# A change to a kernel

A Trainium2 kernel in raw Bass. Each change is traced through the code before it is run; then its result is given, and at the end why.

## The inputs

From the reference program:

~~~python
D_MODEL = 1024
BATCH = 1
SEQ = 256
DEPTH = 2
HEAD_DIM = 64
NSA_HEADS = 6
NSA_KV_GROUPS = 2
NSA_REP = NSA_HEADS // NSA_KV_GROUPS
N_BRANCH = 3
CMP_LEN = 32
CMP_STRIDE = 16
CMP_HIDDEN = 2 * HEAD_DIM
SEL_BLOCK = 64
SEL_TOP_N = 16
WINDOW = 512
NSA_Q_BLOCK = 32
MLA_HEADS = 5
MLA_Q_RANK = 256
MLA_KV_RANK = 128
MLA_NOPE_DIM = 64
MLA_ROPE_DIM = 32
MLA_V_DIM = 64
ATTN_Q_BLOCK = 128
RET_HEADS = 5
RET_CHUNK = 128
ROPE_THETA = 500000.0
PARTIAL_ROPE_DIM = HEAD_DIM // 4
RET_THETA = 10000.0
D_FF = 4 * D_MODEL
NORM_EPS = 1e-6
NEG_INF = -1e30
FORCE_SCORE = 1e9
NSA_Q_W = NSA_HEADS * HEAD_DIM
NSA_KV_W = NSA_KV_GROUPS * HEAD_DIM
NSA_GATE_W = NSA_HEADS * N_BRANCH
MLA_OUT_W = MLA_HEADS * MLA_V_DIM
RET_W = RET_HEADS * HEAD_DIM
MIX_WIDTH = NSA_Q_W + MLA_OUT_W + RET_W
IN_SIZES = (NSA_Q_W, NSA_KV_W, NSA_KV_W, NSA_KV_W, NSA_KV_W, NSA_KV_W, NSA_KV_W, NSA_GATE_W,
            MLA_Q_RANK, MLA_KV_RANK, MLA_ROPE_DIM, RET_W, RET_W, RET_W, RET_W)
CTX_LEN = 256
def setup_inputs(seed=0):
    out = dict(first_inputs(seed))
    for name, value in second_inputs(seed + 1).items():
        if name != "x":
            out[name + "_2"] = value
    return out
def setup_inputs(seed=0):
    import zlib
    import numpy as np
    out = dict(_drawn_inputs(seed))
    spreads = {}
    factors = {'ln1_gain': 2.784,
     'cmp_pos_k': 8.0,
     'mla_q_norm': 8.0,
     'mla_kv_norm': 8.0,
     'ret_gn_gain': 6.633,
     'final_gain': 2.807,
     'ctx_2': 3.464,
     'ab_b_ada_2': 8.0,
     'ab_norm_g_2': 8.0,
     'ab_conv_b_2': 8.0,
     'ab_ln_g_2': 8.0,
     'ab_ln_b_2': 8.0,
     'ab_q_norm_g_2': 8.0,
     'ab_k_norm_g_2': 8.0,
     'cd_b_ada_2': 8.0,
     'cd_norm_g_2': 7.008,
     'cd_rpb_2': 8.0}
    for name, (base, spread) in spreads.items():
        noise = np.random.default_rng([zlib.crc32(name.encode()), seed]).standard_normal(out[name].shape)
        drawn = base * np.exp(spread * noise) if base else spread * noise
        out[name] = __import__('jax').numpy.asarray(drawn.astype(out[name].dtype))
    for name, factor in factors.items():
        out[name] = (out[name] * factor).astype(out[name].dtype)
    return out
~~~

## The kernel

This version passes the check below. Parts that the changes do not touch are left out, as marked.

~~~python
from contextlib import ExitStack, contextmanager
import numpy as np
import concourse.bass as bass
from concourse import mybir
F32 = mybir.dt.float32
F32R = mybir.dt.float32r
I32 = mybir.dt.int32
ALU = mybir.AluOpType
ACT = mybir.ActivationFunctionType
AX = mybir.AxisListType
P = 128
D = 1024
KC = D // P
SEQ = 256
TT = SEQ // P
DEPTH = 2
DFF = 4 * D
# ... lines 18 to 23 stand in the diff
PART = SLAB // 4
PARTS = 3
ROW_RSTD = 56
AHEAD = 2
BANK = 512
NSA_H, NSA_G, NSA_R = 6, 2, 3
MLA_H, MLA_NOPE, MLA_PE, MLA_QK = 5, 64, 32, 96
RET_H = 5
Q0, KCMP0, KSLC0, KWIN0 = 0, 384, 512, 640
# ... lines 33 to 37 left out
NSA_PAIRS = ((0, 3), (1, 4), (2, 5))
N_CMP = (SEQ - 32) // 16 + 1
# ... lines 40 to 42 left out
AB_VAL0, AB_GATE0, AB_Q0, AB_K0, AB_V0, AB_Z0, AB_N = 0, 512, 1024, 1536, 1664, 1792, 2816
B_HEADS, B_KV = 8, 2
# ... lines 45 to 47 left out
CD_F0, CD_Q0, CD_K0, CD_V0, CD_Z0, CD_N = 0, 512, 1024, 1536, 2048, 3072
D_HEADS, C_GROUPS = 8, 4
GRID_W, ROWS, N_DR, N_DC = 64, 4, 7, 31
# ... lines 51 to 56 left out
COL_GROUPS, GROUP_COLS = 4, 32
# ... lines 58 to 65 left out
        self.engine, self.done, self.n = engine, done, 0
# ... lines 67 to 92 left out
def build_program(nc, dram, out):
    plan, first, first_part = slab_plan()
    with ExitStack() as ctx:
        def sbuf(name, shape, dt=F32):
            return ctx.enter_context(nc.sbuf_tensor(name, shape, dt))
# ... lines 98 to 101 left out
        ident = sbuf("ident", [P, P])
# ... lines 103 to 114 left out
        col_mask = sbuf("col_mask", [P, GRID_W])
        onehot = sbuf("onehot", [N_DC, 2 * GRID_W - 1])
        rpb = sbuf("rpb", [N_DC, 2, D_HEADS * N_DR])
        banks = ctx.enter_context(nc.psum_tensor("banks", [P, 8, BANK], F32))
# ... lines 119 to 125 left out
        padded = ctx.enter_context(nc.semaphore("padded"))
# ... lines 127 to 172 left out
        def multiply(dst, left, right, first_one, last_one, shares_bank=False):
# ... lines 174 to 178 left out
        def adapt_products(pe, layer, s, bank, signal=True):
# ... lines 180 to 205 left out
        def stage(*names):
            n_stages[0] += 1
            sems = [nc.alloc_semaphore(f"{n}_{n_stages[0]}") for n in names]
            yield sems
            nc.clear_and_free_semaphores(sems)
            nc.all_engine_barrier()
        def accumulate(dst, pairs):
            n = len(pairs)
            for i, (lhsT, rhs) in enumerate(pairs):
                mm = nc.tensor.matmul(dst, lhsT, rhs, start=(i == 0), stop=(i == n - 1))
            return mm
# ... lines 217 to 329 left out
                def _(sp):
                    load_behind(sp, key, n_slabs)
                @block.gpsimd
                def _(pool):
                    norm["gpsimd"](pool)
                @block.tensor
                def _(pe):
                    norm["tensor"](pe)
                    for s in range(n_slabs):
                        if s >= 2:
                            pe.wait_ge(evacuated, s - 1)
                        multiply_slab(pe, key, s, hidden, widths[s], tiles_of[s], norm)
# ... lines 342 to 357 left out
                def _(dve):
                    norm["vector"](dve)
                    for q in range(4 * n_slabs):
                        split_own(split_lo, dve, key, q)
                    split_ahead(split_lo, dve, key)
        def multiply_slab(pe, key, s, hidden, width, tiles, norm=None):
            hi, lo = hidden
            for q in range(4):
# ... lines 366 to 370 left out
                for kk in range(2):
                    k = 2 * q + kk
                    for t in tiles:
                        cols = slice(t * P, (t + 1) * P)
                        mm = multiply(banks[:, 4 * (s % 2) + t, 0:width], (hi[:, k, cols], lo[:, k, cols]),
                                      (wh[:, kk, 0:width], wl[:, kk, 0:width]), k == 0, k == KC - 1)
# ... lines 377 to 389 stand in the diff
                        if g >= 8:
                            pe.wait_ge((copied0, copied1)[g % 2], (g - 8) // 2 + 1)
                        for j, src in enumerate(blocks):
                            w = src.shape[-1]
                            mm = nc.tensor.transpose(banks[0:w, g % 8, j * P:(j + 1) * P], src, ident[:])
# ... lines 395 to 402 stand in the diff
                            for copy in copies:
                                last = copy(nc.vector, banks[:, g % 8, :])
# ... lines 405 to 412 stand in the diff
                            for copy in copies:
                                last = copy(nc.scalar, banks[:, g % 8, :])
                            last.then_inc(copied1, 1)
        def copy_out(engine, dst, src, scale=None, bias=None):
# ... lines 417 to 423 left out
        def out_project(key, turned_y, tiles, gates=None):
            with stage("gated") as (gated,), nc.Block() as block:
                @block.sync
                def _(sp):
                    load_behind(sp, key, 2)
                @block.tensor
                def _(pe):
                    for s in range(2):
                        multiply_slab(pe, key, s, turned_y, BANK, tiles)
                @block.scalar
                def _(act):
                    for q in range(8):
                        split_own(split_hi, act, key, q)
                    split_ahead(split_hi, act, key)
                @block.vector
                def _(dve):
                    def add_products(s):
                        cols = slice(s * BANK, (s + 1) * BANK)
                        products_done(dve, key, s)
                        if gates is not None:
                            for t in tiles:
                                nc.vector.tensor_tensor(mixed[:, t, cols], banks[:, 4 * s + t, :],
                                                        gates[t // 2][:, cols], ALU.mult).then_inc(gated, 1)
# ... lines 447 to 457 left out
                    add_products(1)
# ... lines 459 to 465 stand in the diff
                       "turned_copied", "values_ready", "weighed", "dve_step", "aside_step") as (
# ... lines 467 to 470 left out
                def _(pe):
# ... lines 472 to 485 stand in the diff
                            pe.wait_ge(turned_copied, i - 1)
                        for c in range(units[i]["width"] // P):
                            mm = nc.tensor.transpose(banks[:, T + i % 2, c * P:(c + 1) * P],
                                                     probs[:, i % 3, c * P:(c + 1) * P], ident[:])
# ... lines 490 to 504 stand in the diff
# ... lines 505 to 507 left out
                def _(dve):
                    noted = [0]
                    def note(instruction):
                        noted[0] += 1
                        instruction.then_inc(dve_step, 1)
                        return noted[0]
# ... lines 514 to 561 stand in the diff
# ... lines 562 to 564 left out
                def _(act):
                    def exponential(i):
                        act.wait_ge(max_ready, i + 1)
                        if i >= 3:
# ... lines 569 to 578 stand in the diff
# ... lines 579 to 582 left out
                        nc.scalar.copy(probsT[:, i % 2, 0:w], banks[:, T + i % 2, 0:w]).then_inc(turned_copied, 1)
# ... lines 584 to 590 left out
        def rope_steps(dve, step, v, cos, sin, half, temps):
            T, H = v.shape[1], v.shape[2]
# ... lines 593 to 606 left out
        def first_block():
# ... lines 608 to 614 stand in the diff
                gn_gain = sb("gn_gain", [P, RET_H * HD])
                cosT, sinT = sb("cosT", [P, TT, ROPE_N]), sb("sinT", [P, TT, ROPE_N])
                nmax, total, inverse = (sb(n, [P, 6, 2]) for n in ("nmax", "total", "inverse"))
                k2 = sb("k2", [P, 2, NSA_G, P])
                flat = sb("flat", [P, 2, CMP_LP, GROUP_COLS])
                kcT, vc = sb("kcT", [P, N_CMP]), sb("vc", [N_CMP, NSA_G, HD])
                branch = sb("branch", [P, 2, TT * 18])
# ... lines 622 to 629 stand in the diff
                    latents = sb2("latents", [P, 3, SEQ])
# ... lines 631 to 641 stand in the diff
# ... lines 642 to 649 left out
                    units = []
# ... lines 651 to 662 stand in the diff
                            causal, plain_weigh(NSA_H * HD + h * HD, (0, 1))))
# ... lines 664 to 671 left out
                with nc.Block() as block:
                    @block.sync
                    def _(sp):
                        for t in range(TT):
                            sp.dma_start(x[:, t, :], dram["x"][:, t, :]).then_inc(x_here, 16)
                        sp.dma_start(ident[:], dram["ident"]).then_inc(tables_here, 16)
                        sp.dma_start(feats[:], dram["feats"]).then_inc(tables_here, 16)
                    @block.gpsimd
                    def _(pool):
                        nc.gpsimd.memset(minus_half[:], -0.5)
                        nc.gpsimd.memset(flat[:], 0.0)
                        nc.gpsimd.memset(cond_pad, 0.0).then_inc(padded, 1)
# ... lines 684 to 692 left out
                def find_angles(dve, step, angles_ready):
# ... lines 694 to 714 left out
# ... lines 715 to 726 stand in the diff
                    ln1, ln2, qn, kvn = f[:, 0:8], f[:, 8:16], f[:, 16:18], f[:, 18:19]
# ... lines 728 to 745 left out
        def scope(layer):
# ... lines 747 to 755 stand in the diff
                return nc.vector.scalar_tensor_tensor(out=here, in0=product, scalar=inverse, in1=here,
                                                      op0=ALU.mult, op1=ALU.add)
            return weigh
        def plain_weigh(column, tiles):
            def weigh(r, product, inverse):
                return nc.vector.tensor_scalar(mixed[:, tiles[r], column:column + HD], product, inverse, None, ALU.mult)
            return weigh
        def project_and_prepare(layer, hidden, widths, proj, four, cosT, sinT, gn_gain, branch, find_angles,
# ... lines 764 to 766 left out
            with stage("evacuated", "dve_step", "pool_step", "sums_ready", "rstd_ready", "tanh_ready", "gain_here",
# ... lines 768 to 780 left out
                def _(pe):
                    norm["tensor"](pe)
                    for s in range(n_slabs):
                        if s >= 2:
                            pe.wait_ge(evacuated, s - 1)
                        multiply_slab(pe, key, s, hidden, widths[s], (0, 1), norm)
# ... lines 787 to 820 left out
                def _(dve):
# ... lines 822 to 861 left out
# ... lines 862 to 886 stand in the diff
                                              bank[0:HD, :].rearrange("p (b s) -> p b s", b=2))]))
# ... lines 888 to 894 left out
            def latent(dst, c0, scale):
                return lambda engine, bank: copy_out(engine, dst, bank[:, c0:c0 + SEQ], scale)
# ... lines 897 to 903 stand in the diff
# ... lines 904 to 909 left out
            with stage("dve_step", "flat_ready", "partial_ready", "hidden_ready", "inner_ready", "tanh_ready",
# ... lines 911 to 914 left out
                def _(sp):
                    for i in range(first["cmp_k", layer], first["adapt1", layer]):
                        load_half(sp, i + SLOTS)
# ... lines 918 to 958 left out
                def _(dve):
# ... lines 960 to 990 left out
# ... lines 991 to 997 stand in the diff
                        keep_adapted(dve, layer, 0, 7)
                @block.scalar
                def _(act):
                    nc.scalar.activation(scratch_ret(), proj[:, 0:TT, RG0:RG0 + RET_H * HD], ACT.Tanh,
                                         scale=0.5).then_inc(ret_tanh_ready, 1)
# ... lines 1003 to 1014 left out
                    nc.scalar.activation(tanh, inner, ACT.Tanh, scale=float(np.sqrt(2 / np.pi))).then_inc(tanh_ready, 1)
# ... lines 1016 to 1037 left out
                def _(sp):
                    load_behind(sp, ("adapt1", layer), 2)
# ... lines 1040 to 1111 left out
                def _(sp):
                    load_behind(sp, ("adapt3", layer), 3)
                @block.scalar
                def _(act):
                    if layer == 0:
                        for s, bank in ((3, 7), (4, 0), (5, 1)):
                            keep_adapted(act, layer, s, bank)
# ... lines 1119 to 1164 left out
                def _(pool):
                    step = InOrder(pool, pool_step)
                    pool.wait_ge(sums_ready, 1)
                    step(nc.gpsimd.tensor_scalar(rstd[:, 0:N], sums[:, 16:16 + N], 1.0 / HD, EPS, ALU.mult, ALU.add))
                    nc.gpsimd.tensor_tensor(rstd[:, 0:N], rstd[:, 0:N], minus_half[:, 0:N], ALU.pow).then_inc(rstd_ready, 1)
# ... lines 1170 to 1183 left out
                def _(act):
                    for g in range(n_groups):
                        act.wait_ge(turned, g + 1)
                        nc.scalar.copy(hi[:, g * per:(g + 1) * per, 0:T * P],
                                       banks[:, g, :].rearrange("p (k s) -> p k s", k=per)).then_inc(high_ready, 1)
# ... lines 1189 to 1206 left out
                def _(sp):
                    if layer == DEPTH - 1:
                        load_const(sp, x[:, TT:2 * TT, :], dram["ctx"])
                    load_behind(sp, key, 2 * FFN_GROUPS)
                    sp.wait_ge(loaded, n_loaded[0])
                @block.gpsimd
                def _(pool):
                    norm["gpsimd"](pool)
# ... lines 1215 to 1296 left out
                def _(pe):
                    if not store:
                        turn_conditions(pe, turned)
# ... lines 1300 to 1308 left out
                def _(act):
                    nc.scalar.activation(mixed[:, 1, :], x[:, 1, :], ACT.Square,
                                         accum_out=sums[:, 1:2]).then_inc(squares_summed, 1)
# ... lines 1312 to 1329 left out
        def second_block():
            with ExitStack() as local:
                def sb(name, shape, dt=F32):
                    return local.enter_context(nc.sbuf_tensor(name, shape, dt))
# ... lines 1334 to 1338 left out
                with scope("ab") as sb2:
# ... lines 1340 to 1344 left out
                    with scope("ab") as sb3:
                        hidden = [sb3(n, [P, KC, 2 * SEQ], F32R) for n in ("h_hi", "h_lo")]
                        project_and_convolve("ab_in", hidden, proj, uT, conv_w, conv_b, head_gains, axial,
# ... lines 1348 to 1372 stand in the diff
                               lambda done: convolution_taps(uT, conv_w, conv_b, TAPS_WITH_SLABS, None, done, None))
# ... lines 1374 to 1380 left out
                with scope("cd") as sb2:
                    proj = sb2("proj", [P, 4, CD_N])
                    with scope("cd") as sb3:
                        hidden = [sb3(n, [P, KC, 2 * SEQ], F32R) for n in ("h_hi", "h_lo")]
# ... lines 1385 to 1391 stand in the diff
                    def bias_of(t, h, n=1):
                        i = t * D_HEADS + h
                        c0 = (CD_F0, CD_Z0)[i // 8] + (i % 4) * SEQ
                        return proj[:, 2 + i // 4 % 2, c0:c0 + n * SEQ]
                    with scope("cd_fourier") as sb3:
                        fgT = sb3("fgT", [P, C_GROUPS, SEQ])
# ... lines 1398 to 1407 stand in the diff
                                               bank.rearrange("p (k s) -> p k s", k=2))]))
# ... lines 1409 to 1424 stand in the diff
                with scope("cd_out") as sb2:
# ... lines 1426 to 1428 left out
        def turn_conditions(pe, turned):
# ... lines 1430 to 1432 left out
            mm.then_inc(turned, 1)
        def add_biases(dve, turned, ada_ready):
            dve.wait_ge(turned, 1)
# ... lines 1436 to 1473 left out
        def project_and_convolve(key, hidden, proj, uT, conv_w, conv_b, head_gains, axial,
# ... lines 1475 to 1479 left out
            H = B_HEADS + B_KV
            HEADS_A_PART = 8
            with stage("evacuated", "tanh_ready", "glu_ready", "glu_turned", "uT_ready", "zeroed", "tap_done",
# ... lines 1483 to 1498 left out
                def _(pool):
# ... lines 1500 to 1502 left out
                    pool.wait_ge(sums_ready, 4 * H)
# ... lines 1504 to 1510 stand in the diff
                    for s in range(n_slabs):
# ... lines 1512 to 1523 left out
                def _(act):
                    norm["scalar"](act)
                    def copy_products(s):
                        products_done(act, key, s)
                        for t in tiles:
                            nc.scalar.copy(proj[:, t, s * BANK:s * BANK + widths[s]],
                                           banks[:, 4 * (s % 2) + t, 0:widths[s]]).then_inc(evacuated, 1)
                            if s == 1:
                                act.wait_ge(evacuated, 4 + t + 1)
                                nc.scalar.activation(mixed[:, t, 0:BANK], proj[:, t, AB_GATE0:AB_GATE0 + BANK],
                                                     ACT.Tanh, scale=0.5).then_inc(tanh_ready, 1)
# ... lines 1535 to 1572 left out
        def prepare_axial_heads(proj, gains, axial, flat):
            H = B_HEADS + B_KV
# ... lines 1575 to 1579 left out
                def _(pe):
                    spread_gates(pe, 0, 2, rows_ready)
# ... lines 1582 to 1593 left out
                def _(act):
                    copy_gates(act, 2, rows_ready)
                @block.vector
                def _(dve):
                    step = InOrder(dve, dve_step)
                    scale_heads(nc.vector, step, slice(0, 2))
                    rope(dve, step, qk[:, 0:TT, :, :], axial[:, 0, :, :], axial[:, 1, :, :], HD // 2, temps)
                @block.gpsimd
                def _(pool):
                    scale_heads(nc.gpsimd, InOrder(pool, pool_step), slice(2, 4))
# ... lines 1604 to 1611 left out
                def _(sp):
                    sp.dma_start(ln_rows[:], dram["rows"][:, 0:2 * BANK].broadcast_to([P, 2 * BANK])
                                 ).then_inc(rows_here, 16)
# ... lines 1615 to 1679 left out
                def _(act):
                    for t in range(T):
                        nc.scalar.activation(tanh_z[:, t, :], proj[:, t, z0:z0 + D], ACT.Tanh,
                                             scale=0.5).then_inc(tanh_ready, 1)
                    copy_gates(act, 1, rows_ready)
                @block.tensor
                def _(pe):
                    spread_gates(pe, 1, 1, rows_ready)
# ... lines 1688 to 1705 left out
                def _(sp):
                    for dst, name in ((wf, "w_fourier"), (dft_c, "dft_c"), (dft_t, "dft_t")):
                        sp.dma_start(dst[:], dram[name]).then_inc(tables_here, 16)
# ... lines 1709 to 1745 left out
                def _(act):
                    for b in range(C_GROUPS // 2):
                        act.wait_ge(tokens_ready, 2 * b + 2)
                        nc.scalar.copy(frT[:, 2 * b:2 * b + 2, :],
                                       banks[:, 4 + b, :].rearrange("p (g s) -> p g s", g=2)).then_inc(tokens_copied, 1)
# ... lines 1751 to 1758 left out
        def add_window(dve, bias_of, half, bank0):
            table = banks[:, bank0:bank0 + 4, 0:8 * 56].rearrange("p b (j h r) -> p r h b j", j=8, h=D_HEADS)
            b = slice(4 * half, 4 * half + 4)
            mask = col_mask[:].rearrange("p (b j) -> p b j", j=8)[:, b, :].unsqueeze(1).broadcast_to([P, 4, 4, 8])
            for t in range(TT):
# ... lines 1764 to 1771 stand in the diff
# ... lines 1772 to 1786 left out
    cols = [c for pair in NSA_PAIRS for h in pair for c in range(h * HD, (h + 1) * HD)]
# ... lines 1788 to 1823 left out
    t["col_mask"] = np.tile(np.where(ok, 0.0, NEG), (2, 1))
# ... lines 1825 to 1827 left out
    cols = list(range(AB_Q0))
# ... lines 1829 to 1831 left out
    for kv in range(B_KV):
# ... lines 1833 to 1886 left out
~~~

## The check

Each version is built for the chip and then run in the instruction-level simulator with its race detector on. The run must end, and the outputs must be finite and agree with the reference within bounds. A version can fail by a data race, a semaphore race, a deadlock, NaN or inf, wrong values, a read of memory that it has not written, or a refusal by the build. The simulator fills memory that was never written with NaN and refuses most reads of bytes that still belong to an earlier tile. The race detector takes semaphore waits and drains, with what follows from them, as order. Queue order serves between TensorE's matmuls and transposes, except in the row-tile case below; on another engine it does not order a compute instruction's write after an earlier compute instruction's read, whatever the distance. It also counts as data races, when nothing orders them, two engines on one PSUM bank and 32-partition quadrant, reads included; two matmuls from different row tiles of one tiling mode into one bank and quadrant; and two Pool instructions in which different Q7 cores both read or both write the same 16 partitions, the cores being counted from each operand's start partition. A wait on an engine's compute instruction covers its earlier compute instructions. Most reads of SBUF or PSUM bytes last written under another tensor's name are refused, padding included.

## Change 1, to the kernel above

~~~diff
--- before.py
+++ after.py
@@ -18,6 +18,7 @@
 HD = 64
 EPS = 1e-6
 NEG = -1e30
+FAR = 3e38
 SLAB = 4096
 HALF = SLAB // 2
 SLOTS = 5
@@ -377,13 +378,8 @@
                 mm.then_inc(part_used, 1)
         def products_done(engine, key, s):
             engine.wait_ge(part_used, first_part[key] + 4 * (s + 1))
-        def transpose_groups(groups, padded=None):
-            with stage("turned", "copied0", "copied1", "cleared") as (turned, copied0, copied1, cleared), \
-                    nc.Block() as block:
-                @block.gpsimd
-                def _(pool):
-                    if padded is not None:
-                        nc.gpsimd.memset(padded[:], 0.0).then_inc(cleared, 1)
+        def transpose_groups(groups):
+            with stage("turned", "copied0", "copied1") as (turned, copied0, copied1), nc.Block() as block:
                 @block.tensor
                 def _(pe):
                     for g, (blocks, _) in enumerate(groups):
@@ -395,8 +391,6 @@
                         mm.then_inc(turned, 1)
                 @block.vector
                 def _(dve):
-                    if padded is not None:
-                        dve.wait_ge(cleared, 1)
                     for g, (_, copies) in enumerate(groups):
                         if g % 2 == 0:
                             dve.wait_ge(turned, g + 1)
@@ -405,8 +399,6 @@
                             last.then_inc(copied0, 1)
                 @block.scalar
                 def _(act):
-                    if padded is not None:
-                        act.wait_ge(cleared, 1)
                     for g, (_, copies) in enumerate(groups):
                         if g % 2 == 1:
                             act.wait_ge(turned, g + 1)
@@ -459,7 +451,7 @@
         def attend(units, buffers, aside=None):
             probs, probsT, nmax, total, inverse = buffers
             n_units = len(units)
-            S, T, O = 0, 3, 5
+            S, T, O = 0, 4, 6
             TURN, VALUES, WEIGH = 2, 4, 5
             SUMS = 6
             with stage("scores_ready", "max_ready", "probs_ready", "probs_turned",
@@ -472,14 +464,14 @@
                     def scores(i):
                         if i >= 3:
                             pe.wait_ge(probs_ready, i - 2)
-                        causal = units[i].get("causal")
-                        if causal is not None:
-                            nc.tensor.matmul(banks[:, S + i % 3, 0:3 * P], causal[0], causal[1], start=True, stop=False,
-                                             skip_group_check=True)
-                        for qT, kT, c0, n, _ in units[i]["rows"]:
-                            mm = nc.tensor.matmul(banks[:, S + i % 3, c0:c0 + n], qT, kT, start=causal is None,
-                                                  stop=True, skip_group_check=causal is not None)
-                        mm.then_inc(scores_ready, 1)
+                        pair = range(i, min(i + 2, n_units))
+                        n_rows = len(units[i]["rows"])
+                        for r in range(n_rows):
+                            for u in pair:
+                                qT, kT, c0, n, _, _ = units[u]["rows"][r]
+                                mm = nc.tensor.matmul(banks[:, S + u % 4, c0:c0 + n], qT, kT, start=True, stop=True)
+                                if r == n_rows - 1:
+                                    mm.then_inc(scores_ready, 1)
                     def turn(i):
                         pe.wait_ge(probs_ready, i + 1)
                         if i >= 2:
@@ -490,15 +482,15 @@
                         mm.then_inc(probs_turned, 1)
                     def values(i):
                         pe.wait_ge(turned_copied, i + 1)
-                        if i >= 3:
-                            pe.wait_ge(weighed, i - 2)
-                        for r, (_, _, c0, n, vs) in enumerate(units[i]["rows"]):
-                            mm = accumulate(banks[:, O + i % 3, r * HD:(r + 1) * HD],
+                        if i >= 2:
+                            pe.wait_ge(weighed, i - 1)
+                        for r, (_, _, c0, n, vs, _) in enumerate(units[i]["rows"]):
+                            mm = accumulate(banks[:, O + i % 2, r * HD:(r + 1) * HD],
                                             [(probsT[:, i % 2, c0 + c * P:c0 + (c + 1) * P], v)
                                              for c, v in enumerate(vs)])
                         mm.then_inc(values_ready, 1)
                     for i in range(n_units + VALUES):
-                        if i < n_units:
+                        if i < n_units and i % 2 == 0:
                             scores(i)
                         if TURN <= i < n_units + TURN:
                             turn(i - TURN)
@@ -514,48 +506,43 @@
                     def step_both(i, w):
                         unit = units[i] if i < n_units else None
                         done = units[w] if w >= 0 else None
-                        src = banks[:, S + i % 3, :]
-                        masked = None
+                        gates = None if done is None else done.get("gates")
+                        src = banks[:, S + i % 4, :]
                         if unit is not None:
                             dve.wait_ge(scores_ready, i + 1)
-                            if unit["mask"] is not None:
-                                m = src[:, 0:unit["mask"].free_size()]
-                                masked = note(nc.vector.scalar_tensor_tensor(
-                                    out=m, in0=m, scalar=unit["scale"], in1=unit["mask"], op0=ALU.mult, op1=ALU.add))
                         if done is not None:
                             R = len(done["rows"])
+                            here = inverse[:, w % 3, 0:R]
                             dve.wait_ge(probs_ready, w + 1)
-                            inverted = note(nc.vector.reciprocal(inverse[:, w % 3, 0:R], total[:, w % SUMS, 0:R]))
+                            inverted = note(nc.vector.reciprocal(here, total[:, w % SUMS, 0:R]))
                         if unit is not None:
-                            if masked:
-                                dve.wait_ge(dve_step, masked)
-                            if done is not None and done.get("gates") is not None:
-                                row_max(i, unit, src, 0)
-                                dve.wait_ge(dve_step, inverted)
-                                for r in range(R):
-                                    here = inverse[:, w % 3, r:r + 1]
-                                    inverted = note(nc.vector.tensor_tensor(here, here, done["gates"][r], ALU.mult))
-                                last = row_max(i, unit, src, 1)
-                            else:
-                                for r in range(len(unit["rows"])):
-                                    last = row_max(i, unit, src, r)
+                            last = row_max(i, unit, src, 0)
+                        if gates is not None:
+                            dve.wait_ge(dve_step, inverted)
+                            inverted = note(nc.vector.tensor_tensor(here, here, gates, ALU.mult))
+                        if unit is not None:
+                            for r in range(1, len(unit["rows"])):
+                                last = row_max(i, unit, src, r)
                             last.then_inc(max_ready, 1)
-                        elif done is not None and done.get("gates") is not None:
-                            dve.wait_ge(dve_step, inverted)
-                            for r in range(R):
-                                here = inverse[:, w % 3, r:r + 1]
-                                inverted = note(nc.vector.tensor_tensor(here, here, done["gates"][r], ALU.mult))
                         if done is not None:
                             dve.wait_ge(dve_step, inverted)
                             dve.wait_ge(values_ready, w + 1)
                             for r in range(R):
-                                last = done["weigh"](r, banks[:, O + w % 3, r * HD:(r + 1) * HD],
+                                last = done["weigh"](r, banks[:, O + w % 2, r * HD:(r + 1) * HD],
                                                      inverse[:, w % 3, r:r + 1])
                             last.then_inc(weighed, 1)
                     def row_max(i, unit, src, r):
-                        _, _, c0, n, _ = unit["rows"][r]
-                        return nc.vector.tensor_reduce(nmax[:, i % 3, r:r + 1], src[:, c0:c0 + n], AX.X, ALU.max,
-                                                       negate=True)
+                        _, _, c0, n, _, mask = unit["rows"][r]
+                        least = nmax[:, i % 3, r:r + 1]
+                        if mask is None:
+                            return nc.vector.tensor_reduce(least, src[:, c0:c0 + n], AX.X, ALU.min)
+                        m, so_far = mask.free_size(), FAR
+                        if m < n:
+                            so_far = nmax[:, i % 3, r + 1:r + 2]
+                            dve.wait_ge(dve_step, note(nc.vector.tensor_reduce(so_far, src[:, c0 + m:c0 + n], AX.X,
+                                                                               ALU.min)))
+                        here = src[:, c0:c0 + m]
+                        return nc.vector.tensor_tensor_reduce(here, here, mask, 1.0, so_far, ALU.add, ALU.min, least)
                     more = iter(()) if aside is None else aside(aside_step)
                     for i in range(n_units + WEIGH):
                         step_both(i, i - WEIGH)
@@ -569,10 +556,10 @@
                             act.wait_ge(probs_turned, i - 2)
                         if i >= SUMS:
                             act.wait_ge(weighed, i - SUMS + 1)
-                        src = banks[:, S + i % 3, :]
-                        for r, (_, _, c0, n, _) in enumerate(units[i]["rows"]):
+                        src = banks[:, S + i % 4, :]
+                        for r, (_, _, c0, n, _, _) in enumerate(units[i]["rows"]):
                             last = nc.scalar.activation(probs[:, i % 3, c0:c0 + n], src[:, c0:c0 + n], ACT.Exp,
-                                                        bias=nmax[:, i % 3, r:r + 1],
+                                                        scale=-1.0, bias=nmax[:, i % 3, r:r + 1],
                                                         accum_out=total[:, i % SUMS, r:r + 1])
                         last.then_inc(probs_ready, 1)
                     def copy_turned(i):
@@ -608,7 +595,7 @@
             with ExitStack() as local:
                 def sb(name, shape, dt=F32):
                     return local.enter_context(nc.sbuf_tensor(name, shape, dt))
-                causal = (sb("causal_ident", [P, P], F32R)[:], sb("causal_mask", [P, 3 * P], F32R)[:])
+                causal = sb("causal_mask", [P, 3 * P])[:]
                 cmp_add = sb("cmp_add", [P, TT * 16])
                 cmp_keep = sb("cmp_keep", [P, TT * 16])
                 feats = sb("feats", [P, DEPTH, 51])
@@ -622,8 +609,7 @@
                 decay = sb("decay", [P, RET_H, 3 * P])
                 scratch = mixed[:, 2:4, :].rearrange("p a b -> p (a b)")
                 def mixers(layer, sb2, proj, qn, kvn, pos_of):
-                    fT = sb2("fT", [P, 9, SEQ])
-                    k_padded = sb2("k_padded", [P, 2, NSA_G, SEQ])
+                    fT = sb2("fT", [P, 11, SEQ])
                     mqT, mkT = (sb2(n, [MLA_QK, MLA_H, SEQ]) for n in ("mqT", "mkT"))
                     mla_q, mla_k = (sb2(n, [P, TT, MLA_H * MLA_QK]) for n in ("mla_q", "mla_k"))
                     mla_v = sb2("mla_v", [P, TT, MLA_H * HD])
@@ -631,11 +617,11 @@
                     probs, probsT = sb2("probs", [P, 3, 3 * P]), sb2("probsT", [P, 2, 3 * P])
                     four = sb2("four", [P, 4, 640])
                     temps = [four[:, i, :] for i in range(4)]
-                    transpose_heads(proj, fT, k_padded, k2, latents, qn, kvn)
+                    transpose_heads(proj, fT, k2, latents, qn, kvn)
                     small_products(layer, proj, latents, k2, flat, pos_of, kcT, vc, mla_q, mla_k, mla_v,
                                    cosT, sinT, four)
                     groups = []
-                    for src, dst, scale in ((mla_q, mqT, MLA_QK ** -0.5), (mla_k, mkT, None)):
+                    for src, dst, scale in ((mla_q, mqT, -MLA_QK ** -0.5), (mla_k, mkT, None)):
                         for h0 in range(0, MLA_H, 2):
                             hs = range(h0, min(h0 + 2, MLA_H))
                             blocks = [src[:, t, h * MLA_QK:(h + 1) * MLA_QK] for h in hs for t in range(TT)]
@@ -651,12 +637,13 @@
                     for b, v0 in enumerate((VSLC0, VWIN0)):
                         for pair in range(3):
                             for g in range(NSA_G):
+                                lanes = slice(g * HD, (g + 1) * HD)
                                 units.append(causal_unit(
-                                    fT[:, pair, :], k_padded[:, b, g, :],
+                                    fT[lanes, pair, :], fT[lanes, 9 + b, :],
                                     [proj[:, t, v0 + g * HD:v0 + (g + 1) * HD] for t in range(TT)],
                                     causal, add_weigh(NSA_PAIRS[pair][g] * HD),
-                                    [branch[:, 0, t * 18 + NSA_PAIRS[pair][g] * 3 + b + 1:
-                                            t * 18 + NSA_PAIRS[pair][g] * 3 + b + 2] for t in range(TT)]))
+                                    branch[:, 0, :].rearrange("p (t n) -> p t n", t=TT)[
+                                        :, :, NSA_PAIRS[pair][g] * 3 + b + 1]))
                     for h in range(MLA_H):
                         units.append(causal_unit(
                             mqT[:, h, :], mkT[:, h, :], [mla_v[:, t, h * HD:(h + 1) * HD] for t in range(TT)],
@@ -715,12 +702,12 @@
                     yield
                     nc.vector.tensor_scalar(quarter, quarter, np.pi / 2, None, ALU.add).then_inc(angles_ready, 1)
                     yield
-                    nc.vector.tensor_copy(causal[0], ident[:])
-                    yield
                     nc.vector.tensor_reduce(select[:], ident[:].rearrange("p (j n) -> p n j", j=COL_GROUPS),
                                             AX.X, ALU.add)
                     yield
-                    nc.vector.tensor_copy(causal[1], mask_here)
+                    nc.vector.tensor_scalar(causal, mask_here, -1.0, None, ALU.mult)
+                    yield
+                    nc.vector.tensor_scalar(col_mask[:], col_mask[:], -1.0, None, ALU.mult)
                     yield
                 for layer in range(DEPTH):
                     f = feats[:, layer, :]
@@ -747,9 +734,9 @@
             with ExitStack() as local:
                 yield lambda name, shape, dt=F32: local.enter_context(nc.sbuf_tensor(f"{name}_{layer}", shape, dt))
         def causal_unit(qT, kT, vs, causal, weigh, gates=None):
-            return {"rows": [(qT[:, 0:P], kT[:, 0:P], 0, P, vs[0:1]),
-                             (qT[:, P:2 * P], kT[:, 0:2 * P], P, 2 * P, vs)],
-                    "width": 3 * P, "mask": None, "causal": causal, "weigh": weigh, "gates": gates}
+            return {"rows": [(qT[:, 0:P], kT[:, 0:P], 0, P, vs[0:1], causal[:, 0:P]),
+                             (qT[:, P:2 * P], kT[:, 0:2 * P], P, 2 * P, vs, causal[:, P:3 * P])],
+                    "width": 3 * P, "weigh": weigh, "gates": gates}
         def add_weigh(column):
             def weigh(t, product, inverse):
                 here = mixed[:, t, column:column + HD]
@@ -862,25 +849,21 @@
                     advance(more)
         def scratch_ret():
             return mixed[:, 0:TT, 704:704 + RET_H * HD]
-        def transpose_heads(proj, fT, k_padded, k2, latents, qn, kvn):
+        def transpose_heads(proj, fT, k2, latents, qn, kvn):
             def cols(c0, w):
                 return [proj[:, t, c0:c0 + w] for t in range(TT)]
-            def pad_keys(branch, parity):
-                lanes = slice(parity * HD, (parity + 1) * HD)
-                return lambda engine, bank: copy_out(engine, k_padded[lanes, branch, parity, :],
-                                                     bank[lanes, branch * SEQ:(branch + 1) * SEQ])
             def to_fT(b, scales=(None, None)):
                 if scales[0] == scales[1]:
                     return [lambda engine, bank: copy_out(engine, fT[:, b:b + 2, :],
                                                           bank.rearrange("p (b s) -> p b s", b=2), scales[0])]
                 return [lambda engine, bank, i=i: copy_out(engine, fT[:, b + i, :], bank[:, i * SEQ:(i + 1) * SEQ],
                                                            scales[i]) for i in range(2)]
-            q_scale = HD ** -0.5
+            q_scale = -HD ** -0.5
             order = [Q0, Q0 + P, Q0 + 2 * P, KSLC0, KWIN0, RQ0, RQ0 + P, RK0, RK0 + P]
             order[3:5] = []
             groups = [(cols(order[b], P) + cols(order[b + 1], P), to_fT(b, scales))
                       for b, scales in ((0, (q_scale, q_scale)), (2, (q_scale, None)), (4, (None, None)))]
-            groups.append((cols(KSLC0, P) + cols(KWIN0, P), [pad_keys(b, g) for b in range(2) for g in range(2)]))
+            groups.append((cols(KSLC0, P) + cols(KWIN0, P), to_fT(9)))
             groups.append((cols(order[6], P), [lambda engine, bank: copy_out(engine, fT[:, 6, :], bank[:, 0:SEQ])]))
             groups.append((cols(RQ0 + 2 * P, HD) + cols(RK0 + 2 * P, HD), [
                 lambda engine, bank: copy_out(engine, fT[0:HD, 7:9, :],
@@ -897,7 +880,7 @@
             groups.append((cols(CQ0, P) + cols(CQ0 + P, P),
                            [latent(latents[:, 0, :], 0, qn[:, 0:1]), latent(latents[:, 1, :], SEQ, qn[:, 1:2])]))
             groups.append((cols(CKV0, P), [latent(latents[:, 2, :], 0, kvn)]))
-            transpose_groups(groups, k_padded)
+            transpose_groups(groups)
         def small_products(layer, proj, latents, k2, flat, pos_of, kcT, vc, mla_q, mla_k, mla_v, cosT, sinT, four):
             h_w1, h_small = [first[name, layer] for name in ("cmp_k", "cmp_v")], first["small", layer]
             w1 = [ring[:, h % SLOTS, :].rearrange("p (l h) -> p l h", l=CMP_LP) for h in h_w1]
@@ -991,7 +974,7 @@
                     a, b = ROPE_M
                     rope(dve, step, q4[:, :, :, MLA_NOPE:MLA_QK], cosT[:, :, a:b], sinT[:, :, a:b], b - a, temps)
                     dve.wait_ge(cmp_ready, 1)
-                    nc.vector.tensor_scalar(kcT[:], banks[:, 0, 384:384 + N_CMP], 0.5, None, ALU.mult)
+                    nc.vector.tensor_scalar(kcT[:], banks[:, 0, 384:384 + N_CMP], -0.5, None, ALU.mult)
                     nc.vector.tensor_scalar(vc[:, :, :].rearrange("p g d -> p (g d)"), banks[0:N_CMP, 0, 0:P], 0.5,
                                             None, ALU.mult)
                     if layer:
@@ -1348,25 +1331,24 @@
                                              ((0, 1, 2, 3), sc[0], sh[0]))
                     with scope("ab_heads") as sb3:
                         prepare_axial_heads(proj, head_gains, axial, sb3("four", [P, 4 * 640]))
-                    hT = sb2("heads_T", [P, 4, 2 * SEQ])
-                    k_padded = sb2("k_padded", [P, B_KV, 2 * SEQ])
-                    groups = [([proj[:, t, AB_Q0 + i * P:AB_Q0 + (i + 1) * P] for t in range(4)],
-                               [lambda engine, bank, i=i: copy_out(engine, hT[:, i, :], bank)]) for i in range(4)]
-                    groups.append(([proj[:, t, AB_K0:AB_K0 + P] for t in range(4)],
-                                   [lambda engine, bank, kv=kv: copy_out(engine, k_padded[kv * HD:(kv + 1) * HD, kv, :],
-                                                                         bank[kv * HD:(kv + 1) * HD, :])
-                                    for kv in range(B_KV)]))
-                    transpose_groups(groups, k_padded)
+                    hT = sb2("heads_T", [P, 5, 2 * SEQ])
+                    transpose_groups([([proj[:, t, AB_Q0 + i * P:AB_Q0 + (i + 1) * P] for t in range(4)],
+                                       [lambda engine, bank, i=i: copy_out(engine, hT[:, i, :], bank)])
+                                      for i in range(5)])
                     units = []
-                    for h in range(B_HEADS):
-                        kv, i = h // 4, h % 4
-                        vs = [proj[:, t, AB_V0 + kv * HD:AB_V0 + (kv + 1) * HD] for t in range(4)]
+                    for i in range(B_HEADS // 2):
+                        lanes = [slice(kv * HD, (kv + 1) * HD) for kv in range(B_KV)]
+                        heads = [i + kv * B_HEADS // 2 for kv in range(B_KV)]
+                        vs = [[proj[:, t, AB_V0 + kv * HD:AB_V0 + (kv + 1) * HD] for t in range(4)]
+                              for kv in range(B_KV)]
                         for t in range(TT):
-                            units.append({"rows": [(hT[:, i, t * P:(t + 1) * P], k_padded[:, kv, :], 0, BANK, vs)],
-                                          "width": BANK, "mask": None, "weigh": plain_weigh(BANK + h * HD, (t,))})
-                        units.append({"rows": [(hT[:, i, t * P:(t + 1) * P], k_padded[:, kv, SEQ:2 * SEQ],
-                                                (t - 2) * SEQ, SEQ, vs[2:4]) for t in (2, 3)],
-                                      "width": BANK, "mask": None, "weigh": plain_weigh(BANK + h * HD, (2, 3))})
+                            for kv, (l, h) in enumerate(zip(lanes, heads)):
+                                units.append({"rows": [(hT[l, i, t * P:(t + 1) * P], hT[l, 4, :], 0, BANK, vs[kv], None)],
+                                              "width": BANK, "weigh": plain_weigh(BANK + h * HD, (t,))})
+                        for kv, (l, h) in enumerate(zip(lanes, heads)):
+                            units.append({"rows": [(hT[l, i, t * P:(t + 1) * P], hT[l, 4, SEQ:2 * SEQ],
+                                                    (t - 2) * SEQ, SEQ, vs[kv][2:4], None) for t in (2, 3)],
+                                          "width": BANK, "weigh": plain_weigh(BANK + h * HD, (2, 3))})
                     ln_rows = sb2("ln_rows", [P, 2 * BANK])
                     with scope("ab_attend") as sb3:
                         attend(units, (sb3("probs", [P, 3, BANK]), sb3("probsT", [P, 2, BANK])) + sums2,
@@ -1385,7 +1367,7 @@
                         project("cd_in", hidden, [BANK] * 6, [own, own, both, both, own, own], proj,
                                 (both, sc[1], sh[1]))
                     kT = sb2("kT", [P, 4, 2 * SEQ])
-                    q_padded = sb2("q_padded", [P, D_HEADS // 2, 2, SEQ])
+                    qT = sb2("qT", [P, D_HEADS // 2, SEQ])
                     wf = sb2("wf", [P, C_GROUPS, P])
                     dft_c = sb2("dft_c", [P, 2 * P])
                     dft_t = sb2("dft_t", [P, 2, TT, SEQ])
@@ -1398,10 +1380,9 @@
                         groups = []
                         for i in (0, 2):
                             groups.append(([proj[:, t, CD_Q0 + k * P:CD_Q0 + (k + 1) * P] for k in (i, i + 1) for t in own],
-                                           [lambda engine, bank, i=i, g=g: copy_out(
-                                               engine, q_padded[g * HD:(g + 1) * HD, i:i + 2, g, :],
-                                               bank[g * HD:(g + 1) * HD, :].rearrange("p (k s) -> p k s", k=2),
-                                               HD ** -0.5) for g in range(2)]))
+                                           [lambda engine, bank, i=i: copy_out(
+                                               engine, qT[:, i:i + 2, :],
+                                               bank.rearrange("p (k s) -> p k s", k=2), -HD ** -0.5)]))
                             groups.append(([proj[:, t, CD_F0 + k * P:CD_F0 + (k + 1) * P] for k in (i, i + 1) for t in own],
                                            [lambda engine, bank, i=i: copy_out(
                                                engine, fgT[:, i:i + 2, :],
@@ -1409,16 +1390,17 @@
                         for i in range(4):
                             groups.append(([proj[:, t, CD_K0 + i * P:CD_K0 + (i + 1) * P] for t in both],
                                            [lambda engine, bank, i=i: copy_out(engine, kT[:, i, :], bank)]))
-                        transpose_groups(groups, q_padded)
+                        transpose_groups(groups)
                         fourier_and_bias(fgT, wf, dft_c, dft_t, sb3, bias_of)
                     units = []
-                    for h in range(D_HEADS):
-                        vs = [proj[:, t, CD_V0 + h * HD:CD_V0 + (h + 1) * HD] for t in both]
+                    for k in range(D_HEADS // 2):
                         for t in own:
-                            units.append({"rows": [(q_padded[:, h // 2, h % 2, t * P:(t + 1) * P], kT[:, h // 2, :],
-                                                    0, BANK, vs)],
-                                          "width": BANK, "scale": 1.0, "mask": bias_of(t, h),
-                                          "weigh": plain_weigh(BANK + h * HD, (t,))})
+                            for h in (2 * k, 2 * k + 1):
+                                lanes = slice(h % 2 * HD, (h % 2 + 1) * HD)
+                                vs = [proj[:, t2, CD_V0 + h * HD:CD_V0 + (h + 1) * HD] for t2 in both]
+                                units.append({"rows": [(qT[lanes, k, t * P:(t + 1) * P], kT[lanes, k, :], 0, BANK, vs,
+                                                        bias_of(t, h))],
+                                              "width": BANK, "weigh": plain_weigh(BANK + h * HD, (t,))})
                     with scope("cd_attend") as sb3:
                         attend(units, (sb3("probs", [P, 3, BANK]), sb3("probsT", [P, 2, BANK])) + sums2)
                     gate_by_z(proj, 2, CD_Z0)
@@ -1504,7 +1486,7 @@
                     step(nc.gpsimd.tensor_scalar(rstd[:, 0:4 * H], sums[:, 0:4 * H], 1.0 / HD, EPS, ALU.mult, ALU.add))
                     step(nc.gpsimd.tensor_tensor(rstd[:, 0:4 * H], rstd[:, 0:4 * H], minus_half[:, 0:4 * H], ALU.pow))
                     q = rstd[:, 0:4 * H].rearrange("p (t h) -> p t h", t=4)[:, :, 0:B_HEADS]
-                    nc.gpsimd.tensor_scalar(q, q, HD ** -0.5, None, ALU.mult)
+                    nc.gpsimd.tensor_scalar(q, q, -HD ** -0.5, None, ALU.mult)
                 @block.tensor
                 def _(pe):
                     norm["tensor"](pe)
@@ -1764,8 +1746,8 @@
                 for h0 in (0, 4):
                     four = bias_of(t, h0, 4).rearrange("p (h r b j) -> p h r b j", h=4, r=ROWS, b=8)
                     for rk in range(ROWS):
-                        last = nc.vector.tensor_tensor(four[:, :, rk, b, :], table[:, rk - 2 * t + 3, h0:h0 + 4, :, :],
-                                                       mask, ALU.add)
+                        last = nc.vector.tensor_tensor(four[:, :, rk, b, :], mask,
+                                                       table[:, rk - 2 * t + 3, h0:h0 + 4, :, :], ALU.subtract)
             return last
         first_block()
         final_norm(dram["final_gain"], False)
~~~

### Trace

1. The hunks in order.
   - `FAR = 3e38` is added.
   - `transpose_groups` loses its padding memset, the semaphore `cleared`, and the waits on it in vector and scalar.
   - `attend` gets `S, T, O = 0, 4, 6`: scores in banks 0-3, turned probs in 4-5, outputs in 6-7.
   - `scores(i)` now issues units i and i+1 together on even i; `values` waits one unit tighter.
   - `step_both` and `row_max` use a min over negated scores, with `tensor_tensor_reduce` adding the mask; gates go in one instruction.
   - `exponential` uses `S + i % 4` and `scale=-1.0`.
   - `causal` becomes one fp32 mask; `fT` grows to 11 blocks; `k_padded` goes.
   - Signs flip on the query scales, `kcT`, `causal` and `col_mask`.
   - `hT` has 5 blocks, `qT` replaces `q_padded`, the units are reordered, and `add_window` subtracts the table.

2. Padding removal. Could a reader still meet unfilled bytes? NSA keys come from `fT[lanes, 9 + b, :]`, and `to_fT(9)` copies `fT[:, 9:11, :]` on all 128 partitions. `hT[:, 4, :]` is filled by the group with i = 4, whose columns start at `AB_Q0 + 4 * P` = 1536 = `AB_K0`. `qT[:, i:i + 2, :]` for i = 0, 2 covers all four blocks. Lhs and rhs share `lanes`, so both start at partition 0 or both at 64. The waits removed were on the removed memset only. Closed by those copies.

3. Row tiles. The two units of a pair contract over partitions 0-63 and 64-127. Could two row tiles meet in one bank? Unit u writes bank u % 4. Even units use lanes 0-63 and banks 0 and 2, odd ones use lanes 64-127 and banks 1 and 3, since the 12 NSA units alternate g, the AB units alternate kv, and the CD units alternate h % 2. The MLA units use 96 partitions from 0, a different tiling mode, and reuse a bank only after its reader. The Trainium skill's TensorE page states that matmuls start and complete in program order, so the increments of `scores_ready` come as u, u+1. Row counts agree within every pair (2/2, 1/1), and the `min` covers an odd tail. Closed.

4. Score-bank reuse. Scores(4) waits `probs_ready >= 2`, so exponentials 0 and 1 are done and banks 0 and 1 are free. Scores(6) waits for 4, freeing banks 2 and 3 (units 2, 3). Scores(2) needs no wait, as banks 2 and 3 are fresh. The in-place mask add of unit u precedes its exponential through `max_ready`. Closed.

5. Output banks. `values(2)` waits `weighed >= 1`, so unit 0 has left bank 6; `values(3)` waits for 2. In general `values(i)` needs unit i-2 weighed. Could that deadlock? PE trip i runs `values(i - 4)` and needs unit i-6, weighed in DVE step i-1. That step needs scores of unit i-1, already issued by trip i-1 at the latest, `probs_ready >= i-5`, and `values_ready >= i-5`, meaning `values(i-6)` from PE trip i-2. No cycle appears.

6. The small buffers indexed by unit: does the new pairing still order their reuse? `nmax[:, i % 3, ...]` is written by DVE in `row_max` and read by ScalarE as `bias=nmax[:, i % 3, r:r + 1]`. Unit i therefore overwrites the slot read by exponential i-3. In the earlier code the cover was indirect. `scores(i)` did `pe.wait_ge(probs_ready, i - 2)`, meaning exponential i-3 was done, and DVE then did `dve.wait_ge(scores_ready, i + 1)`.

7. The new code by hand.
   - PE trip 0: units 0 and 1, no wait, `scores_ready` reaches 2.
   - PE trip 1: nothing.
   - PE trip 2: `scores(2)` comes first; `if i >= 3` is false, so there is no wait; units 2 and 3 bring `scores_ready` to 4. Only then does `turn(0)` wait on `probs_ready >= 1`.
   - DVE steps 0, 1, 2 fill slots 0, 1, 2. Step 3 waits `scores_ready >= 4`, which PE met without any knowledge of ScalarE.
   - In step 3, w = 3 - 5 = -2, so `done` is None and the waits on `probs_ready` and `values_ready` are skipped.
   - `row_max(3, ...)` then writes `nmax[:, 0, 0:1]`.
   - Exponential 0, on ScalarE, reads `nmax[:, 0, 0:1]` after `max_ready >= 1`; nothing says it has finished.

8. Is there another order into DVE step 3? The `dve_step` waits in `row_max` are on DVE's own instructions. `max_ready` goes from DVE to ScalarE, not back. The `aside` generators could wait, but the CD call `attend(units, (...) + sums2)` has no `aside`, so it gets `iter(())`. The few unseen lines about the loop (562-564) cannot be judged, yet the printed step has no wait on `probs_ready` for that exponential.

9. A middle trip. Unit 7 follows `scores(6)`, which waited `probs_ready >= 4`, so exponentials 0-3 are done. Slot 7 % 3 = 1 is read by exponential 4, which needs `probs_ready >= 5`. In step 7, w = 2 and the wait is `probs_ready >= 3`, but only after or beside weaker facts; `values_ready` of step 6 gives `values(1)`, which says nothing of exponential 4. So odd units lack the order and even units have it: unit 6 uses slot 0, read by exponential 3, covered by 4.

10. The other slots. `probs[:, i % 3]` is held by `probs_turned`; `total[:, i % 6]` by `weighed`; `inverse[:, w % 3]` has DVE users only, with DVE's own wait on `dve_step` in each group. These close.

11. Signs. Negated queries give -s, a mask of +1e30 is added, min gives -max, and `exp(-1 * x + min)` restores the softmax. `kcT` is negated together with the NSA queries, so their product is unchanged. `add_window` stores mask minus table with a negated mask. `tensor_tensor_reduce` has one PSUM and one SBUF input. Values look consistent.

12. Weighing. The first fault met is the write of `nmax` slot 0 in unit 3 against ScalarE's read in exponential 0, unordered on every build and already present in the first attention call. Values could come out right in a favourable timing, but a detector that takes only waits and drains, with what follows from them, as order would report it. The forecast is a data race on `nmax`.

Verdict before the run: it fails with a data race (chance of passing: 8 in 100).

### Result

The version failed with a data race.

~~~text
RaceCondition: Single-core race (core 0)
WRITE(nmax) without proper synchronization with prior op READ(nmax) which is Activation instruction #72, but this WRITE is only synchronized with Activation instructions through #71.
Prior Instruction I-1625 : ACT Activation wait:S[max_ready_6]>=1 out=[dt.float32@probs_0_set:[[1152, 128], [1, 128]], dt.float32@total_set:[[12, 128], [1, 1]]] in=[dt.float32@banks_set:[[4096, 128], [1, 128]], dt.float32@nmax_set:[[12, 128], [1, 1]], -1, 0] func=ActivationFunctionType.Exp 
Current Instruction I-1455 : DVE TENSOR_TENSOR_REDUCE_ADD_MIN wait:S[scores_ready_6]>=4 out=[dt.float32@banks_set+1536:[[4096, 128], [1, 128]], dt.float32@nmax_set:[[12, 128], [1, 1]]] in=[dt.float32@banks_set+1536:[[4096, 128], [1, 128]], dt.float32@causal_mask_set:[[384, 128], [1, 128]], 300000000000000000000000000000000000000, 1] isa_opcode=174 verify=True op_name=TENSOR_TENSOR_REDUCE_ADD_MIN rd1_en=True subdim=0 shape=CustomDveShape.TTSS imm2=0.0 row=2 perf_max=0 stateful=False 
  Fil
~~~

## Trying a fix

Step 7 found this: the current instruction, waiting `scores_ready_6` >= 4, is unit 3's `tensor_tensor_reduce`; the prior Activation #72 is exponential 0, reading `nmax` slot 0. A direct `probs_ready` wait before `row_max` restores the order for every odd unit, whatever slot count the unprinted `sums2` has.

~~~diff
--- before.py
+++ after.py
@@ -510,4 +510,6 @@
                         src = banks[:, S + i % 4, :]
                         if unit is not None:
+                            if i >= 3:
+                                dve.wait_ge(probs_ready, i - 2)
                             dve.wait_ge(scores_ready, i + 1)
                         if done is not None:
~~~

Step i now waits for exponential i-3, the last reader of `nmax[:, i % 3]`, which also implies `max_ready` of that unit. That exponential needs only earlier DVE steps and earlier PE turns, so no cycle appears, and no space is added. The paired matmuls, the new reduce with a [P, 1] start in the CD units, and the flipped signs have not been run to the end; a second fault there is the main risk. Chance of passing: 84 in 100.

The patched version passed the check.

The run bears out that DVE step i, waiting until exponential i-3 is done, removes the race, and that no second fault stood behind it in the simulator; the patched version was not run on a chip. It is a cure. For even units from 4 on the wait repeats what `scores(i)` already supplied. For odd units it gives up the overlap of step i's `row_max` with exponential i-3. Pairs, banks and signs stay.

## Why change 1 failed

The rule comes from the check: waits and drains, with what follows from them, order accesses on different engines. Before the change each unit's own `scores(i)` carried the wait for the exponential that last read its slot. The Trainium skill's architecture page calls unsynchronised concurrent access a real hazard, so a late ScalarE on a chip could take a later unit's minimum as its bias (not run).

The trace in hindsight. The forecast was right. Steps 7 and 9 decided it, and both hold on a recount.

Step 8 rested partly on the left-out lines about the loop and on the CD call, while the message shows `causal_mask`, the first block's mask. The message settles that in the first block's call neither those lines nor an `aside` supplies the order for unit 3; it does not speak of the CD call. The patched version keeps the row-tile pairing, banks and signs of steps 2 to 5 and 11 unchanged, so those closings held together in the simulator.

To carry over. When a change issues work in pairs behind one wait, recompute for the second member every buffer slot that the old per-unit wait protected indirectly, small per-unit statistics read by another engine included.
